# A change to a kernel

A Trainium2 kernel in raw Bass. Each change is traced through the code before it is run; then its result is given, and at the end why.

## The inputs

From the reference program:

~~~python
D_MODEL = 1024
BATCH = 1
SEQ = 256
DEPTH = 2
N_META = 16
CHUNK = 128
PAD = CHUNK
ROPE_THETA = 10000.0
EPS = 1e-6
LB_FLOOR = 1e-30
RET_HEADS = 4
RET_DK = 128
RET_DV = 256
HG_HEADS = 8
HG_DK = 128
HG_DV = 128
DA_HEADS = 8
DA_DH = 64
DA_DV = 2 * DA_DH
N_BRANCH = 3
BRANCH_WIDTH = 1024
D_FF = 2816
CONV_W = 3
Q_BLOCK = 128
MASK_VALUE = -1e30
RET_QK_W = RET_HEADS * RET_DK
RET_V_W = RET_HEADS * RET_DV
HG_K_W = HG_HEADS * HG_DK
HG_V_W = HG_HEADS * HG_DV
DA_QK_W = DA_HEADS * 2 * DA_DH
DA_V_W = DA_HEADS * DA_DV
IN_SPLITS = (RET_QK_W, RET_QK_W, RET_V_W, RET_V_W, HG_K_W, HG_K_W, HG_V_W, HG_V_W, DA_QK_W, DA_QK_W, DA_V_W, N_BRANCH * D_MODEL)
IN_WIDTH = sum(IN_SPLITS)
F32 = jnp.float32
N_EVEN = (DEPTH + 1) // 2
N_ODD = DEPTH // 2
MEM_LEN = 256
NORM_EPS = 1e-6
MLA_HEADS = 8
MLA_NOPE = 64
MLA_ROPE = 32
MLA_QK = MLA_NOPE + MLA_ROPE
MLA_V = 64
MLA_Q_RANK = 384
MLA_KV_RANK = 256
ROPE_BASE = 10000.0
RW_HEADS = 8
RW_HEAD = 64
RW_DIM = RW_HEADS * RW_HEAD
def setup_inputs(seed=0):
    out = dict(first_inputs(seed))
    for name, value in second_inputs(seed + 1).items():
        if name != "x":
            out[name + "_2"] = value
    return out
def setup_inputs(seed=0):
    import zlib
    import numpy as np
    out = dict(_drawn_inputs(seed))
    spreads = {}
    factors = {'da_subln_g': 2.749,
     'ffn_conv_b': 3.36,
     'mla_q_norm_2': 6.647,
     'mla_kv_norm_2': 3.754,
     'mla_q_hnorm_2': 7.172,
     'mla_k_hnorm_2': 7.194,
     'rw_a0_2': 2.961,
     'rw_ln_b_2': 6.118,
     'ssm_conv_b_2': 3.108,
     'xa_norm_x_2': 7.274,
     'xa_norm_mem_2': 5.133,
     'xa_q_hnorm_2': 8.0,
     'xa_k_hnorm_2': 6.944}
    for name, (base, spread) in spreads.items():
        noise = np.random.default_rng([zlib.crc32(name.encode()), seed]).standard_normal(out[name].shape)
        drawn = base * np.exp(spread * noise) if base else spread * noise
        out[name] = __import__('jax').numpy.asarray(drawn.astype(out[name].dtype))
    for name, factor in factors.items():
        out[name] = (out[name] * factor).astype(out[name].dtype)
    return out
~~~

## The kernel

This version passes the check below. Parts that the changes do not touch are left out, as marked.

~~~python
import math
from contextlib import ExitStack
import numpy as np
import concourse.bass as bass
from concourse import mybir
F32 = mybir.dt.float32
F32R = mybir.dt.float32r
I32 = mybir.dt.int32
U8 = mybir.dt.uint8
ALU = mybir.AluOpType
ACT = mybir.ActivationFunctionType
X = mybir.AxisListType.X
P = 128
NT = 272
NM = 16
PW = 25300
NS = 256
MLT, ADD, SUB, MAX, MIN = ALU.mult, ALU.add, ALU.subtract, ALU.max, ALU.min
TOK = [(0, 16), (16, 128), (144, 128)]
def vec_plan():
    names = []
    for li in range(2):
# ... lines 23 to 28 left out
    at, plan = 0, {}
# ... lines 30 to 33 left out
CONSTS = [("ident", 128), ("ones", 128), ("bones", 128), ("p1", 128), ("p2", 128), ("p3", 128), ("neg", 128),
          ("c1", NT), ("s1", NT), ("c2", NT), ("s2", NT), ("dm", 4 * NT), ("inv3", 1)]
MASKS = 17
def const_plan():
    at, plan = 0, {}
    for n, w in CONSTS:
        plan[n] = (at, w)
        at += w
    return plan, at
class Queue:
    def __init__(self, name, sem, chain):
        self.name, self.sem, self.chain, self.n, self.items = name, sem, chain, 0, []
    def __call__(self, fn, *waits, inc=True):
        w = [x for x in flat(waits)]
        if self.chain and self.n:
            w.append((self.sem, self.n))
        self.items.append((w, fn, self.sem if inc else None, 1))
        if inc:
            self.n += 1
        return (self.sem, self.n)
    @property
    def t(self):
        return (self.sem, self.n)
    def dma(self, out, in_, sem, *waits):
        self.items.append((list(flat(waits)), lambda e: e.dma_start(out, in_), sem, 16))
    def emit(self, eng):
        seen = {}
        for waits, fn, sem, by in self.items:
            for s, v in waits:
                if v > seen.get(id(s), 0):
                    eng.wait_ge(s, v)
                    seen[id(s)] = v
            ins = fn(eng)
            if sem is not None:
                ins.then_inc(sem, by)
def flat(x):
    for y in x:
        if y is None:
            continue
        if isinstance(y, list):
            yield from flat(y)
        else:
            yield y
def bc(ap, n):
    return ap.unsqueeze(len(ap.shape)).broadcast_to(list(ap.shape) + [n])
def build(nc, A, out_ap):
    plan = []
    with ExitStack() as ctx:
        _build(nc, A, out_ap, ctx, "l_", None, plan)
    with ExitStack() as ctx:
        _build(nc, A, out_ap, ctx, "", plan, [])
def _build(nc, A, out_ap, ctx, tag, blocks, seen_blocks):
    def sb(name, shape, dt=F32):
        return ctx.enter_context(nc.sbuf_tensor(tag + name, shape, dt))
    def sem(name):
        return ctx.enter_context(nc.semaphore(tag + name))
    PE = Queue("tensor", sem("s_pe"), False)
    V = Queue("vector", sem("s_v"), True)
    S = Queue("scalar", sem("s_a"), True)
    G = Queue("gpsimd", sem("s_g"), True)
    SY = Queue("sync", sem("s_sy"), False)
    NRAW, NHL = 3, 3
    raw = [sb(f"raw{i}", [P, 2048]) for i in range(NRAW)]
    rsem = [sem(f"s_raw{i}") for i in range(NRAW)]
    WH = [sb(f"wh{i}", [P, 1024], F32R) for i in range(NHL)]
    WL = [sb(f"wl{i}", [P, 1024], F32R) for i in range(NHL)]
    XH, XL = sb("xh", [P, 8, NT], F32R), sb("xl", [P, 8, NT], F32R)
# ... lines 101 to 107 left out
    TB = sb("tb", [P, 2, NT])
    lam_in = TB[:, :, :].rearrange("p a b -> p (a b)")[:, 0:512]
    rs = sb("rs", [P, 2, NT])
    BX = SQ = sb("bx", [P, 4, NT])
    RSb = sb("rsb", [P, 2 * 656])
    PB = sb("pbuf", [P, 2, 2 * NT])
    lbt = sb("lbt", [P, 6, 8])
    with nc.sbuf_tensor(tag + "pool", [P, PW], F32) as POOL:
        pass
    with nc.sbuf_tensor(tag + "hidh", [P, 22, NT], F32R) as HIDH, nc.sbuf_tensor(tag + "hidl", [P, 22, NT], F32R) as HIDL:
        pass
    with nc.sbuf_tensor(tag + "below", [P, 8192], F32), nc.sbuf_tensor(tag + "x2h", [P, 8, NS], F32R) as X2H, \
            nc.sbuf_tensor(tag + "x2l", [P, 8, NS], F32R) as X2L:
        pass
    def pv(at, shape, parts=P):
        n = int(np.prod(shape))
        assert at + n <= PW, (at, shape)
        v = POOL[0:parts, at:at + n]
        if len(shape) == 2:
            v = v.rearrange("p (a b) -> p a b", b=shape[1])
        if len(shape) == 3:
            v = v.rearrange("p (a b c) -> p a b c", b=shape[1], c=shape[2])
        return v
    banks = [ctx.enter_context(nc.psum_tensor(f"{tag}pb{i}", [P, 512], F32)) for i in range(8)]
    bfree = [None] * 8
    pnext = [0]
    def C(n, a=0, b=None):
        at, w = cplan[n]
        return cst[:, at + a:at + (w if b is None else b)]
    def vc(n, j=0, rows=(0, P)):
        at, w = plan[n]
        return vec[rows[0]:rows[1], at + j:at + j + 1]
# ... lines 140 to 142 left out
    def load(dst, src):
        S.dma(dst, src, s_in)
        nin[0] += 16
# ... lines 146 to 150 left out
    IN = (s_in, nin[0])
# ... lines 152 to 155 left out
    ONE = sm[:, 62:63]
    V(lambda e: e.memset(ONE, 1.0))
    V(lambda e: e.tensor_copy(msk[:, :, :], POOL[:, 2200:2200 + MASKS * P].rearrange("p (a b) -> p a b", b=P)), IN)
    rsfree = [None, None]
    bxfree = sqfree = [None] * 4
    tbfree = [None, None]
    def mm(out, l, r, a, z, *w, inc=None):
        return PE(lambda e: e.matmul(out, lhsT=l, rhs=r, start=a, stop=z, skip_group_check=True),
                  *w, inc=z if inc is None else inc)
    def tr(out, i, idn, *w, inc=True):
        return PE(lambda e: e.transpose(out, i, idn), *w, inc=inc)
    spent = [0.0]
    def width(o):
        n_ = 1
        for x in o.shape[1:]:
            n_ *= x
        return n_
    def cost(Q, o, times=1):
        spent[0] += (0.25 + width(o) / 1200) if Q is S else (0.13 + times * width(o) / 960)
    table = [None]
    def tables(f):
        if f in (ACT.Exp, ACT.Ln):
            if table[0] != "ln_exp":
                S.items.append(([], lambda e: e.preload_act_table_set("natural_log_exp_and_others"), None, 0))
                table[0] = "ln_exp"
        elif f in (ACT.Sigmoid, ACT.Sin):
            table[0] = "other"
    def tt(Q, o, a, b, op, *w):
        cost(Q, o)
        return Q(lambda e: e.tensor_tensor(o, a, b, op), *w)
    def ts(Q, o, a, s1, op0, s2=None, op1=None, *w):
        cost(Q, o)
        if op1 is None:
            return Q(lambda e: e.tensor_scalar(o, a, s1, None, op0), *w)
        return Q(lambda e: e.tensor_scalar(o, a, s1, s2, op0, op1), *w)
    def stt(o, a, s, b, op0, op1, *w):
        cost(V, o)
        return V(lambda e: e.scalar_tensor_tensor(out=o, in0=a, scalar=s, in1=b, op0=op0, op1=op1), *w)
    def act(o, i, f, *w, scale=1.0, bias=0.0, acc=None):
        tables(f)
        cost(S, o)
        if acc is None:
            return S(lambda e: e.activation(o, i, f, bias=bias, scale=scale), *w)
        return S(lambda e: e.activation(o, i, f, bias=bias, scale=scale, accum_out=acc), *w)
    def cp(Q, o, i, *w):
        cost(Q, o)
        if Q is S:
            return S(lambda e: e.activation(o, i, ACT.Copy), *w)
        return Q(lambda e: e.tensor_copy(o, i), *w)
    def rcp(o, i, *w):
        cost(V, o, 6)
        return V(lambda e: e.reciprocal(o, i), *w)
    def sigm(o, i, *w, scale=1.0):
        if scale < 0:
            t = ts(V, o, i, 44.0, MIN, None, None, *w)
        else:
            t = ts(V, o, i, -44.0, MAX, None, None, *w)
        act(o, o, ACT.Exp, t, scale=-scale)
        act(o, o, ACT.Ln, bias=ONE[0:o.shape[0]])
        return act(o, o, ACT.Exp, scale=-1.0)
    def rsqrt_mean(dst, src, n, eps, *w):
        act(dst, src, ACT.Ln, *w, scale=1.0 / n, bias=eps)
        return act(dst, dst, ACT.Exp, scale=-0.5)
    class Norm:
        def __init__(self, src, n, kt=8):
            self.src, self.n, self.kt, self.done, self.pending = src, n, kt, 0, []
        def push(self, k, w):
            sq = SQ[:, k % 4, 0:self.n]
            t = act(sq, self.src[:, k, :], ACT.Square, w, sqfree[k % 4])
            self.pending.append((k, sq, t))
        def sum(self, keep=0):
            while len(self.pending) > keep:
                k, sq, t = self.pending.pop(0)
                m = mm(banks[7][:, 0:self.n], C("ones"), sq, self.done == 0, self.done == self.kt - 1,
                       t, bfree[7] if self.done == 0 else None, inc=True)
                sqfree[k % 4] = m
                self.done += 1
                self.last = m
        def finish(self, dst, gname, w=None):
            self.sum()
            assert self.done == self.kt
            n_ = self.n
            t = rsqrt_mean(rs[:, 0, 0:n_], banks[7][:, 0:n_], self.kt * P, EPS6, self.last, V.t)
            bfree[7] = t
            out = []
            for k in range(self.kt):
                x = BX[:, k % 4, 0:n_]
                q = stt(x, self.src[:, k, :], vc(gname, k), rs[:, 0, 0:n_], MLT, MLT, t, bxfree[k % 4])
                out.append(split_x(k, x, n_, q, w))
                bxfree[k % 4] = out[-1]
            rsfree[0] = V.t
            return out
    def split_x(k, x, n_, *w, to=None):
        hi, lo = to or (XH, XL)
        a = act(hi[:, k, 0:n_], x, ACT.Copy, *w)
        return tt(V, lo[:, k, 0:n_], x, hi[:, k, 0:n_].bitcast(F32), SUB, a)
    def norm_now(src, n_, dst, gname, w):
        nm = Norm(src, n_)
        for k in range(8):
            nm.push(k, w)
            nm.sum(1)
        return nm.finish(dst, gname, w)
    pieces = []
    for bi, (src, kn, cn) in enumerate(blocks or []):
        pieces += [(bi, o, kn) for o in range(0, cn, P)]
    last_piece = {bi: i for i, (bi, _, _) in enumerate(pieces)}
    hlfree = [None] * NHL
    parted = []
    sent = [0]
    def send(bi):
        src, kn, cn = blocks[bi]
        i = bi % NRAW
        w_ = parted[last_piece[bi - NRAW]] if bi >= NRAW else (IN if bi == 0 else None)
        SY.dma(raw[i][:, 0:kn * cn].rearrange("p (k c) -> p k c", c=cn), src, rsem[i], w_)
    def part(upto):
        while len(parted) <= min(upto, len(pieces) - 1):
            g = len(parted)
            bi, o, kn = pieces[g]
            while sent[0] <= bi + NRAW - 1 and sent[0] < len(blocks) and (
                    sent[0] < NRAW or last_piece[sent[0] - NRAW] < g):
                send(sent[0])
                sent[0] += 1
            i, cn = bi % NRAW, blocks[bi][2]
            src = raw[i][:, 0:kn * cn].rearrange("p (k c) -> p k c", c=cn)[:, :, o:o + P]
            hi = WH[g % NHL][:, 0:kn * P].rearrange("p (k c) -> p k c", c=P)
            lo = WL[g % NHL][:, 0:kn * P].rearrange("p (k c) -> p k c", c=P)
            landed = (rsem[i], 16 * (bi // NRAW + 1))
            a = S(lambda e, hi=hi, src=src: e.activation(hi, src, ACT.Copy), landed, hlfree[g % NHL])
            parted.append(G(lambda e, lo=lo, src=src, hi=hi: e.tensor_tensor(lo, src, hi.bitcast(F32), SUB), a))
    taken = [0, 0]
    def take(Wv, k0, kn, c0, cn):
        seen_blocks.append((Wv[:, k0:k0 + kn, c0:c0 + cn], kn, cn))
        if blocks is not None:
            assert blocks[taken[0]][1:] == (kn, cn)
        taken[0] += 1
    def piece():
        g = taken[1]
        taken[1] += 1
        if blocks is not None:
            part(g + NHL - 1)
        return g, parted[g] if blocks is not None else None
    credit = [0.0]
    def step(bg, budget=None):
        if bg is None:
            return False
        credit[0] = min(credit[0], 0.0) + (1e9 if budget is None else budget)
        while credit[0] > 0:
            at_ = spent[0]
            try:
                next(bg)
            except StopIteration:
                credit[0] = 0.0
                return False
            credit[0] -= spent[0] - at_ + 0.05
            if budget is None:
                credit[0] = 0.0
        return True
    def project(W, KT, c0, cn, places, rhs, n, w, evac, bg=None, budget=None):
        Wv = W.rearrange("(k p) c -> p k c", p=P)
        chunks = [(k0, min(8, KT - k0)) for k0 in range(0, KT, 8)]
        bank = []
        for _ in places:
            bank.append(pnext[0] % 3)
            pnext[0] += 1
        for k0, kn in chunks:
            take(Wv, k0, kn, c0, cn)
        for k0, kn in chunks:
            for mi, place in enumerate(places):
                g, there = piece()
                b = bank[mi]
                o = banks[b][:, 0:n]
                hi, lo = WH[g % NHL], WL[g % NHL]
                for k in range(kn):
                    kk = k0 + k
                    xh, xl = rhs(kk)
                    wk = w[kk] if isinstance(w, list) and len(w) == KT else w
                    c = slice(k * P, (k + 1) * P)
                    mm(o, hi[:, c], xh, kk == 0, False, there, wk, bfree[b] if kk == 0 else None)
                    mm(o, hi[:, c], xl, False, False)
                    last = mm(o, lo[:, c], xh, False, kk == KT - 1, inc=k == kn - 1)
                hlfree[g % NHL] = last
                if k0 + kn == KT:
                    bfree[b] = evac(place, o, last)
                step(bg, 2.3 * kn / 8)
    def drain(bg):
        while step(bg):
            pass
    def copier(dst, w=None):
        turn = [0]
        def f(place, o, t):
            turn[0] += 1
            return cp(S if turn[0] % 2 else V, dst(place), o, t, w)
        return f
    def both():
        return [V.t, S.t]
    def linear(W, KT, c0, cn, rhs, n, w, evac, bg=None, base=0):
        for a in range(0, cn, 256):
            c = min(256, cn - a)
            project(W, KT, c0 + a, c, [base + (a + o) // P for o in range(0, c, P)], rhs, n, w, evac, bg)
    def token_major(dst, toks, n, w=None):
        pend = []
        def flush():
            while pend:
                j, x, t = pend.pop()
                b = pnext[0] % 3
                pnext[0] += 1
                o = 0
                outs = []
                for i, (t0, tn) in enumerate(toks):
                    m = tr(banks[b][0:tn, o:o + P], x[:, t0:t0 + tn], ident, t, bfree[b])
                    outs.append((i, tn, o))
                    o += P
                tbfree[j % 2] = m
                Q = S if j % 2 else V
                for i, tn, o in outs:
                    bfree[b] = cp(Q, dst[0:tn, i, j * P:(j + 1) * P], banks[b][0:tn, o:o + P], m, w)
        def f(place, o, t):
            flush()
            x = TB[:, place % 2, 0:n]
            r = cp(V if place % 2 else S, x, o, t, tbfree[place % 2])
            pend.append((place, x, r))
            return r
        f.flush = flush
        return f
    def linear_t(W, KT, c0, cn, rhs, n, w, dst, toks, bg=None, free=None):
        f = token_major(dst, toks, n, free)
        linear(W, KT, c0, cn, rhs, n, w, f, bg)
        f.flush()
    def attention(heads, maps, kd, qf, kf, vf, qtiles, ktiles, causal, ev, bufs, w, obase, lam=None, W3=None, bk=(3, 4, 5, 6, 7)):
        units = [(hh, qi) for hh in range(heads) for qi in range(len(qtiles))]
        e_dim = vf(0, 0).shape[1]
        nq_all = sum(q[1] for q in qtiles)
        pfree = [None, None]
# ... lines 389 to 391 left out
        for u in range(len(units) + 1):
            if u < len(units):
                hh, qi = units[u]
                q0, nq, nk = qtiles[qi]
                b0 = bk[0:maps] if u % 2 == 0 or maps == 2 else (bk[1],)
                ms = []
                for m in range(maps):
                    B = banks[b0[m]]
                    t = mm(B[0:nq, 0:nk], qf(hh, m)[:, q0:q0 + nq], kf(hh, m)[:, 0:nk], True, not causal,
                           w, bfree[b0[m]])
                    if causal:
                        t = mm(B[0:nq, nk - nq:nk], C("ident")[0:nq, 0:nq], C("neg")[0:nq, 0:nq], False, True)
                    ms.append((B, t))
                pb = bufs["P"][u % 2]
                st = sm[:, 32 + 8 * (u % 2):40 + 8 * (u % 2)]
# ... lines 407 to 423 left out
            if pend:
# ... lines 425 to 427 left out
                B = banks[bk[2]]
# ... lines 429 to 442 left out
                if qi == len(qtiles) - 1:
                    O = banks[bk[3 + hh % 2]]
# ... lines 445 to 459 left out
    tt(V, lbt[:, 0, :], vec[:, p1:p1 + 8], vec[:, p0:p0 + 8], SUB, IN)
    def logsig(dst, src, tmp, *w):
        a = act(tmp, src, ACT.Abs, *w)
        act(tmp, tmp, ACT.Exp, scale=-1.0)
        a = act(tmp, tmp, ACT.Ln, bias=ONE)
        return stt(dst, src, 0.0, tmp, MIN, SUB, a, *w)
# ... lines 466 to 485 left out
    PBV = [PB[:, i, :].rearrange("p (m k) -> p m k", m=2) for i in range(2)]
    class Off:
        def __init__(self, base, q0):
            self.base, self.q0 = base, q0
        def __getitem__(self, key):
            r, c = key
            return self.base[r, c.start - self.q0:c.stop - self.q0]
    def wts(q0s, sizes):
        out = []
        for i in range(2):
            o, row = 656 * i, []
            for q0, n in zip(q0s, sizes):
                row.append(Off(RSb[:, o:o + n], q0))
                o += n
            out.append(row)
        return out
    def rope(dst, src, perm, cc, ss, scale, w, bank, j, n=NT, rows=P):
        B = banks[bank]
        tmp = BX[0:rows, j, 0:n]
        t = mm(B[0:rows, 0:n], C(perm)[0:rows, 0:rows], src, True, True, w, bfree[bank])
        t = stt(tmp, B[0:rows, 0:n], scale, ss, MLT, MLT, t, bxfree[j])
        bfree[bank] = t
        stt(dst, src, scale, cc, MLT, MLT, w)
        bxfree[j] = tt(V, dst, dst, tmp, ADD)
        return bxfree[j]
    def rms_out(src, k, n, feat, bank, w, q, onesm=None, rows=P, eps=EPS6):
# ... lines 512 to 523 left out
    HQ, HK, HC = pv(0, [8, NT]), pv(2176, [8, NT]), pv(4352, [8, NT])
    WK = [pv(6528, [4, NT]), pv(7616, [4, NT])]
# ... lines 526 to 528 left out
    HV = pv(9216, [3, 1024])
    DV = pv(12288, [3, 1024])
    DQ, DK = pv(15360, [8, NT]), pv(17536, [8, NT])
    RQ, RK = pv(19712, [4, NT]), pv(20800, [4, NT])
    BH = pv(21888, [8, NT])
    MG = pv(0, [24, NT])
    HGR = pv(6528, [8, NT])
    RV = HV
    DO = DQ
    YB = pv(6528, [8, NT])
    RO = pv(12288, [8, NT])
    RG = DK
    LA = float(np.log(np.float32(1e-30)))
    def halves(x, t0, s, i):
        return x[:, :, t0:NT].rearrange("p h (b two s) -> p h b two s", two=2, s=s)[:, :, :, i, :]
# ... lines 544 to 577 left out
    def hgrn(li, w):
# ... lines 579 to 581 left out
        for half in range(2):
# ... lines 583 to 587 left out
            for lv in range(10):
                Wk = WK[lv % 2]
                if lv < 8:
# ... lines 591 to 598 left out
                    L = R = Wk
                    yield
                elif lv == 8:
# ... lines 602 to 607 left out
                    L = R = Wk
                else:
                    L, R = k_, q_
                    t = kdone
                if lv <= 6 or lv == 9:
                    mi = lv if lv <= 6 else 7
                    for (ti, (t0_, tn), at) in ((1, TOK[1], AT1), (2, TOK[2], AT2), (0, TOK[0], AT0)):
                        if ti == 0 and lv in (4, 5, 6):
                            continue
                        B = 3 + ti
# ... lines 618 to 629 left out
                else:
                    for hd in range(4):
                        B = 6 + hd // 2
# ... lines 633 to 638 left out
                yield
            atd = both()
            for hd in range(4):
                hh = 4 * half + hd
                b = 6 + hd % 2
                O = banks[b]
# ... lines 645 to 649 left out
                a = rms_out(lambda j: O[:, 0:NT], 1, NT, 128, 3, m, 0)
                bfree[b] = rsfree[0] = tt(V, BH[:, hh, :], O[:, 0:NT], rs[:, 0, :], MLT, a)
                yield
            atfree = m
    def retention(w):
        for hh in range(4):
            for buf in (RQ, RK):
                t = rope(buf[:, hh, :], buf[:, hh, :], "p1", C("c1"), C("s1"), 1.0, w, 3, 0)
            yield
            ps = []
            for ti, (t0, tn) in enumerate(TOK):
                B = banks[4 + ti]
                nq = NT - t0
                m = mm(B[0:tn, 0:nq], RK[:, hh, t0:t0 + tn], RQ[:, hh, t0:NT], True, True, t, bfree[4 + ti])
                o = (0, 272, 528)[ti]
                st = RSb[0:tn, o:o + nq]
                at, _ = cplan["dm"]
                dmv = cst[0:tn, at + hh * NT:at + hh * NT + nq]
                bfree[4 + ti] = tt(V, st, B[0:tn, 0:nq], dmv, MLT, m, PE.t if ti == 0 else None)
                ps.append(st)
            tv = V.t
            for e2 in range(2):
                bi = (7, 3)[e2]
                O = banks[bi]
                c = hh * 256 + e2 * 128
                for ti, (t0, tn) in enumerate(TOK):
                    m = mm(O[:, t0:NT], RV[0:tn, ti, c:c + P], ps[ti], ti == 0, ti == 2, tv, w, bfree[bi])
                bfree[bi] = cp(S, RO[:, 2 * hh + e2, :], O[:, 0:NT], m, w)
            a = rms_out(lambda j: RO[:, 2 * hh + j, :], 2, NT, 256, 4, S.t, 0)
            for e2 in range(2):
                rsfree[0] = tt(V, RO[:, 2 * hh + e2, :], RO[:, 2 * hh + e2, :], rs[:, 0, :], MLT, a)
            yield
    def diff_attn(li, w):
# ... lines 683 to 688 left out
        def ev(hh, o, t):
            a = rms_out(lambda j: o, 1, NT, 128, 5, t, 1)
            g = sm[:, 8 * li + 3:8 * li + 4]
            rsfree[1] = stt(DO[:, hh, :], o, g, rs[:, 1, :], MLT, MLT, a)
            return rsfree[1]
        yield from attention(
            8, 2, 64, lambda hh, m: DQ[64 * m:64 * m + 64, hh, :], lambda hh, m: DK[64 * m:64 * m + 64, hh, :],
            lambda hh, ki: DV[0:TOK[ki][1], ki, hh * P:(hh + 1) * P], [(144, 128, 272), (16, 128, 144), (0, 16, 16)],
            TOK, True, ev, {"P": PBV, "wT": wts([0, 16, 144], [272, 256, 128])}, [tr_, w, PE.t], lambda hh: 0,
            lam=lamv[li])
    def glu(w1, half, n, w, conv=None):
        GT, FT = pv(12000, [2, NT]), pv(12544, [4, NT])
        ff = [0]
        def taps(o, t, ch, dsts):
            cw, cb = conv
            t = act(dsts, o, ACT.Identity, t, scale=vc(cw, 3 * ch + 2), bias=vc(cb, ch))
            stt(dsts[:, 1:n], o[:, 0:n - 1], vc(cw, 3 * ch + 1), dsts[:, 1:n], MLT, ADD, t)
            return stt(dsts[:, 2:n], o[:, 0:n - 2], vc(cw, 3 * ch), dsts[:, 2:n], MLT, ADD)
        def tmp():
            ff[0] += 1
            return FT[:, ff[0] % 4, 0:n]
        def gate(place, o, t):
            g = GT[:, place % 2, 0:n]
            if conv:
                src = tmp()
                r = f = taps(o, t, place, src)
            else:
                src, f, r = o, t, None
            s_ = tmp()
            a = act(s_, src, ACT.Sigmoid, f, V.t)
            q = tt(V, g, src, s_, MLT, a)
            return r or q
        def val(place, o, t):
            g = GT[:, place % 2, 0:n]
            x = tmp()
            if conv:
                r = taps(o, t, half // P + place, x)
                q = tt(V, x, x, g, MLT)
            else:
                q = r = tt(V, x, o, g, MLT, t)
            return [r, split_x(place, x, n, q, to=(HIDH, HIDL))] and r
        for a in range(0, half, 256):
            c = min(256, half - a)
            js = [(a + o) // P for o in range(0, c, P)]
            project(w1, 8, a, c, js, rhs_n(n), n, w, gate)
            project(w1, 8, half + a, c, js, rhs_n(n), n, w, val)
        return V.t
    def rhs_n(n):
        return lambda k: (XH[:, k, 0:n], XL[:, k, 0:n])
    def add_to_h(n, nm):
        def f(place, o, t):
            nm.sum(1)
            r = tt(V, h[:, place, 0:n], h[:, place, 0:n], o, ADD, t)
            nm.push(place, r)
            return r
        return f
    names = (("rq", 512), ("rk", 512), ("rv", 1024), ("rg", 1024), ("hq", 1024), ("hf", 1024), ("hi", 1024),
             ("hg", 1024), ("dq", 1024), ("dk", 1024), ("dv", 1024), ("mg", 3072))
    at, off = {}, 0
    for nme, wd in names:
        at[nme] = off
        off += wd
    rhs = rhs_n(NT)
    def to(buf, w=None):
        return copier(lambda j: buf[:, j, :], w)
    d = norm_now(h, NT, None, "nm0", [IN])
    for li in range(2):
        W = A["w_in"][li]
        start = [V.t, PE.t, S.t] if li else None
        linear(W, 8, at["hf"], 1024, rhs, NT, d, to(HK, start))
        gp = hgrn_prep(li, both())
        linear(W, 8, at["hq"], 1024, rhs, NT, d, to(HQ), bg=gp)
        linear_t(W, 8, at["hi"], 1024, rhs, NT, d, HV, TOK, bg=gp)
        drain(gp)
        g1 = hgrn(li, both())
        linear(W, 8, at["dq"], 1024, rhs, NT, d, to(DQ), bg=g1)
        linear(W, 8, at["dk"], 1024, rhs, NT, d, to(DK), bg=g1)
        linear_t(W, 8, at["dv"], 1024, rhs, NT, d, DV, TOK, bg=g1)
        linear(W, 8, at["rq"], 512, rhs, NT, d, to(RQ), bg=g1)
        linear(W, 8, at["rk"], 512, rhs, NT, d, to(RK), bg=g1)
        drain(g1)
        hgd = [V.t, S.t, PE.t]
        g2 = diff_attn(li, hgd)
        linear(W, 8, at["hg"], 1024, rhs, NT, d, to(HGR, hgd), bg=g2)
        linear_t(W, 8, at["rv"], 1024, rhs, NT, d, RV, TOK, bg=g2, free=hgd)
        linear(W, 8, at["mg"], 3072, rhs, NT, d, to(MG, hgd), bg=g2)
        drain(g2)
        w2 = [V.t, S.t, PE.t]
        act(RO, HGR, ACT.Sigmoid, w2)
        for j in (16, 0, 8):
            g3 = act(MG[:, j:j + 8, :], MG[:, j:j + 8, :], ACT.Sigmoid)
        tt(V, HGR, HGR, RO, MLT, g3)
        g4 = tt(V, BH, BH, HGR, MLT)
        g5 = retention([w2, g4])
        linear(W, 8, at["rg"], 1024, rhs, NT, d, to(RG, w2), bg=g5)
        def branch(n_, src, first, bg, w):
            ws = [split_x(k, src[:, k, :], NT, w, PE.t) for k in range(8)]
            def ev_y(place, o, t):
                y = YB[:, place, :]
                if first:
                    return tt(V, y, o, MG[:, 8 * n_ + place, :], MLT, t, g3, w2)
                x = BX[:, 1, :]
                r = tt(V, x, o, MG[:, 8 * n_ + place, :], MLT, t, bxfree[1])
                bxfree[1] = tt(V, y, y, x, ADD)
                return r
            linear(A["w_branch"][li, n_], 8, 0, 1024, rhs, NT, ws, ev_y, bg=bg)
        branch(2, DO, True, g5, w2)
        branch(1, BH, False, g5, g4)
        drain(g5)
        for q in range(2):
            qs = slice(4 * q, 4 * q + 4)
            t = tt(V, RO[:, qs, :], RO[:, qs, :], RG[:, qs, :], MLT, S.t)
            a = act(RG[:, qs, :], RG[:, qs, :], ACT.Sigmoid, t)
            tt(V, RG[:, qs, :], RO[:, qs, :], RG[:, qs, :], MLT, a)
        branch(0, RG, False, None, V.t)
        ws = [split_x(k, YB[:, k, :], NT, V.t, PE.t) for k in range(8)]
        nm = Norm(h, NT)
        linear(A["w_out"][li], 8, 0, 1024, rhs, NT, ws, add_to_h(NT, nm))
        d = nm.finish(None, f"nf{li}", PE.t)
        t = glu(A["w_ffn_in"][li], 2816, NT, d, conv=(f"cw{li}", f"cb{li}"))
        nm = Norm(h if li == 0 else h[:, :, NM:NT], NT if li == 0 else NS)
        linear(A["w_ffn_out"][li], 22, 0, 1024, lambda k: (HIDH[:, k, :], HIDL[:, k, :]), NT, t, add_to_h(NT, nm))
        if li == 0:
            d = nm.finish(None, "nm1", PE.t)
    n = NS
# ... lines 814 to 817 left out
    for k in range(8):
        stt(H2[:, k, :], h[:, k, NM:NT], vc("nfin", k), rs[:, 0, 0:n], MLT, MLT, t, PE.t)
    cp(V, h[:, :, 0:n], H2)
    MEM = pv(PW - 2048, [8, NS])
# ... lines 822 to 828 left out
    UQ, UKV, LW = pv(13312, [3, 768]), pv(15616, [2, 1024]), pv(21504, [1024])
# ... lines 830 to 834 left out
    SW = (s_w, 80)
# ... lines 836 to 838 left out
    ts(V, T3[:, :], C3[:, :], float(1 / (2 * np.pi)), MLT, 12582912.0, ADD)
    ts(V, T3[:, :], T3[:, :], 12582912.0, SUB)
    c1 = 6.28125
    c2 = float(np.float32(np.round((2 * np.pi - c1) * 2 ** 21) / 2 ** 21))
# ... lines 843 to 846 left out
    act(S3[:, :], C3[:, :], ACT.Sin, V.t)
    act(C3[:, :], C3[:, :], ACT.Sin, scale=0.5)
    act(C3[:, :], C3[:, :], ACT.Square)
    ts(V, C3[:, :], C3[:, :], -2.0, MLT, 1.0, ADD, S.t)
# ... lines 851 to 859 left out
    def headnorm(src, dst, rows, feat, gain, w, q, bank, onesm=None, extra=1.0):
        a = rms_out(lambda j: src, 1, n, feat, bank, w, q, rows=rows, onesm=onesm)
        g = gain
        stt(dst, src, g, rs[0:rows, q, 0:n], MLT, MLT, a, w)
        rsfree[q] = V.t
        if extra != 1.0:
            ts(V, dst, dst, extra, MLT)
        return V.t
    def cross(i, nm):
        K_, V_, Q_, O_ = pv(2048, [4, NS]), pv(3072, [2, 512]), pv(4096, [4, NS]), pv(5120, [4, NS])
        wm = []
        for k in range(8):
            x = BX[:, k % 2, 0:n]
            t = ts(V, x, MEM[:, k, :], vc(f"xm{i}", k), MLT, None, None, V.t, PE.t, bxfree[k % 2])
            wm.append(split_x(k, x, n, t, PE.t))
            bxfree[k % 2] = wm[-1]
        def evk(place, o, t):
            return headnorm(o, K_[:, place, :], P, 128, vc(f"xk{i}"), t, place % 2, 3)
        linear(A["xa_wkv"][i], 8, 0, 512, rh, n, wm, evk)
        linear_t(A["xa_wkv"][i], 8, 512, 512, rh, n, wm, V_, TK2)
        d = nm.finish(None, f"xn{i}", PE.t)
        def evq(place, o, t):
            return headnorm(o, Q_[:, place, :], P, 128, vc(f"xq{i}"), t, place % 2, 3, extra=128 ** -0.5)
        linear(A["xa_wq"][i], 8, 0, 512, rh, n, d, evq)
        def ev(hh, o, t):
            return cp(S, O_[:, hh, :], o, t)
        g = attention(4, 1, 128, lambda hh, m: Q_[:, hh, :], lambda hh, m: K_[:, hh, :],
                      lambda hh, ki: V_[:, ki, hh * P:(hh + 1) * P], [(128, 128, 256), (0, 128, 256)], TK2, False, ev,
                      {"P": PBV, "wT": wts([0, 0], [256, 256])}, [V.t, S.t, PE.t], lambda hh: 0)
        drain(g)
        nm = Norm(h[:, :, 0:n], n)
        ws = [split_x(k, O_[:, k, :], n, both(), PE.t) for k in range(4)]
        linear(A["xa_wo"][i], 4, 0, 1024, rh, n, ws, add_to_h(n, nm))
        return nm
    def ffn(i, nm):
        d = nm.finish(None, f"fn{i}", PE.t)
        t = glu(A["ffn_w13"][i], 2816, n, d)
        nm = Norm(h[:, :, 0:n], n)
        if i == 1:
            nm.push = lambda k, w: None
            nm.sum = lambda keep=0: None
        linear(A["ffn_w2"][i], 22, 0, 1024, lambda k: (HIDH[:, k, 0:n], HIDL[:, k, 0:n]), n, t, add_to_h(n, nm))
        return nm
    w = [V.t, PE.t, S.t]
    d = norm_now(h[:, :, 0:n], n, None, "evn", w)
    CL = pv(0, [5, NS])
    CN = pv(1280, [5, NS])
    QH, KH, VH = pv(2560, [8, NS]), pv(4608, [8, NS]), pv(6656, [2, 512])
    MO = pv(7680, [8, NS])
    RR = pv(9728, [14, NS])
    WI = A["ev_w_in"]
    def ev_c(place, o, t):
        if place == 5:
            for hh in range(8):
                r = cp(V, KH[64:96, hh, :], o[64:96, :], t)
            return r
        return cp(S, CL[:, place, :], o, t)
    linear(WI, 8, 0, 640, rh, n, d, ev_c)
    project(WI, 8, 576, 128, [5], rh, n, d, ev_c)
    for (a0_, k_, gn, feat) in ((0, 3, "qn", 384), (3, 2, "kvn", 256)):
# ... lines 920 to 925 left out
        for k in range(k_):
            stt(CN[:, a0_ + k, :], CL[:, a0_ + k, :], vc(gn, k), rs[:, 0, 0:n], MLT, MLT, t)
    cnd = V.t
    def ev_rw(place, o, t):
        return cp(S if place % 2 else V, RR[:, place, :], o, t)
# ... lines 931 to 949 left out
    def mla_prep():
        w = both()
        for hh in range(8):
            for dst, gn, sc in ((QH, "qh", 96 ** -0.5), (KH, "kh", 1.0)):
                x = dst[0:96, hh, :]
                headnorm(x, x, 96, 96, vc(gn, 0, (0, 96)), w, 0, 4)
                rope(x, x, "p3", C3[:, :], S3[:, :], sc, V.t, 3, 0, n=n, rows=96)
            yield
    def ev_m(hh, o, t):
        r0 = 64 * (hh % 2)
        return cp(S, MO[r0:r0 + 64, hh // 2, :], o, t)
    def mla():
        yield from mla_prep()
        yield from attention(8, 1, 96, lambda hh, m: QH[0:96, hh, :], lambda hh, m: KH[0:96, hh, :],
                             lambda hh, ki: VH[:, ki, 64 * hh:64 * hh + 64], [(128, 128, 256), (0, 128, 128)], TK2, True,
                             ev_m, {"P": PBV, "wT": wts([0, 128], [256, 128])}, [V.t, S.t, PE.t],
                             lambda hh: 64 * (hh % 2))
# ... lines 967 to 972 left out
        tmp = BX[:, j % 4, 0:n]
# ... lines 974 to 977 left out
    XW, XG = RR[:, 12, :], RR[:, 13, :]
    CW, AA, GG, KK = pv(13312, [4, NS]), pv(14336, [4, NS]), pv(15360, [4, NS]), pv(16384, [4, NS])
# ... lines 980 to 999 left out
    TMP = pv(0, [4, NS])
# ... lines 1001 to 1003 left out
        V(lambda e, j=j: e.tensor_tensor_scan(CW[:, j, :], ONE.broadcast_to([P, n]), TMP[:, j, :], 0.0, MLT, ADD))
# ... lines 1005 to 1018 left out
    AR = pv(17408, [4, 512]).rearrange("p j (c x t) -> p j c x t", c=2, x=2)
    BT, KT_ = pv(19456, [4, NS]), pv(20480, [4, NS])
    VT = pv(21504, [2, 512])
    TK_ = pv(14336, [2, 512])
    UU = pv(7168, [1, 512])
    WW = pv(12800, [512])
    SS = lam_in[:, 0:256].rearrange("p (j v) -> p j v", j=4)
    EP, EM, EA = pv(1024, [4, NS]), pv(2048, [4, NS]), pv(3072, [4, NS])
# ... lines 1027 to 1054 left out
    for i, src in enumerate((BT, KT_)):
# ... lines 1056 to 1058 left out
    LR = pv(0, [8, 512])
    XX, XT, YY = pv(4096, [8, P]), pv(5120, [8, P]), pv(6144, [8, P])
    t = V(lambda e: e.memset(LR, 0.0), both())
    YO = pv(16384, [4, NS])
    for c in range(2):
# ... lines 1064 to 1093 left out
        for lv in range(1, 7):
            ys = []
            for q in range(2):
                hs = slice(4 * q, 4 * q + 4)
                B = 3 + q
# ... lines 1099 to 1103 left out
            for q in range(2):
                hs = slice(4 * q, 4 * q + 4)
                if lv < 6:
                    B = 5
# ... lines 1108 to 1158 left out
    for j in range(4):
# ... lines 1160 to 1163 left out
        a = rms_out(lambda jj: y, 1, n, 64, 4, V.t, 0, onesm=C("bones"), eps=EPSL)
        stt(y, y, vc("lng", j), rs[:, 0, 0:n], MLT, MLT, a)
        stt(T0_, R_[:, j, :], vc("rk", j), K1[:, j, :], MLT, MLT, PE.t)
        rsfree[0] = V.t
        m = mm(banks[3][:, 0:n], C("bones"), T0_, True, True, V.t)
        bfree[3] = tt(V, T1_, banks[3][:, 0:n], V1[:, j, :], MLT, m)
        stt(y, y, vc("lnb", j), T1_, ADD, ADD)
        tt(V, MO[:, 4 + j, :], y, GG[:, j, :], MLT)
    nm = Norm(h[:, :, 0:n], n)
    ws = [split_x(k, MO[:, k, :], n, both(), PE.t) for k in range(8)]
    linear(A["ev_w_out"], 8, 0, 1024, rh, n, ws, add_to_h(n, nm))
    nm = ffn(0, cross(0, nm))
    d = nm.finish(None, "odn", PE.t)
    Z, XC, BC = pv(0, [16, NS]), pv(4096, [16, NS]), pv(8192, [8, NS])
    CB = pv(10240, [4, 384])
    XTK = pv(11776, [2, 2048])
    DT, CUM = pv(15872, [NS], 32), pv(16128, [NS], 32)
    DTT, CUT = pv(16384, [2, 32]), pv(16448, [2, 32])
    MR = [pv(16512 + 384 * i, [384]) for i in range(4)]
    ER = [pv(18048 + 384 * i, [384]) for i in range(4)]
    WO = A["od_w_in"]
    def ev_dt(place, o, t):
        cp(V, CUM, o[96:128, :], t)
        t = ts(V, CUM, CUM, vc("sdt", 0, (0, 32)), ADD)
        r = t
        act(DT, CUM, ACT.Abs, t)
        act(DT, DT, ACT.Exp, scale=-1.0)
        a = act(DT, DT, ACT.Ln, bias=ONE[0:32])
        stt(DT, CUM, 0.0, DT, MAX, ADD, a)
        act(sm[0:32, 52:53], vc("sal", 0, (0, 32)), ACT.Exp, V.t)
        ts(V, sm[0:32, 53:54], sm[0:32, 52:53], -1.0, MLT, None, None, S.t)
        ts(V, CUM, DT, sm[0:32, 53:54], MLT)
# ... lines 1196 to 1206 left out
    def ev_x(place, o, t):
        j = place % 2
        dst = XC[:, place, :] if place < 16 else BC[:, place - 16, :]
        c = BX[:, j, 0:n]
        s_ = BX[:, 2 + j, 0:n]
        w4 = lambda q: vc("scw", 4 * place + q)
        ts(V, c, o, w4(3), MLT, vc("scb", place), ADD, t)
        for q in (1, 2, 3):
            r = stt(c[:, q:n], o[:, 0:n - q], w4(3 - q), c[:, q:n], MLT, ADD)
        a = act(s_, c, ACT.Sigmoid, r)
        tt(V, dst, c, s_, MLT, a)
        return r
    linear(WO, 8, 2048 + 2048, 1024, rh, n, d, ev_x, base=16)
    linear(WO, 8, 2048, 2048, rh, n, d, ev_x)
    bcd = both()
    for g in range(4):
        for st in range(2):
# ... lines 1224 to 1232 left out
    for ti in range(2):
        for q in range(4):
# ... lines 1235 to 1237 left out
            bfree[b] = cp(S if q % 2 else V, XTK[:, ti, 512 * q:512 * q + 512], banks[b][:, :], m)
    xtd = both()
    def ssd(w):
        mfree = [None] * 4
        for hh in range(32):
            g = hh // 8
            b = 3 + hh % 2
            E_, M_ = ER[hh % 4], MR[hh % 4]
            m = mm(banks[b][:, 0:n], C("ident")[0:32, hh:hh + 1].broadcast_to([32, P]), CUM, True, True, w, bfree[b])
            ts(V, E_[:, 0:n], banks[b][:, 0:n], CUT[:, 0, hh:hh + 1], SUB, 0.0, MIN, m, w)
            bfree[b] = t = ts(V, E_[:, n:384], banks[b][:, P:n], CUT[:, 1, hh:hh + 1], SUB, 0.0, MIN)
            a = act(E_, E_, ACT.Exp, t)
            stt(M_[:, 0:n], E_[:, 0:n], DTT[:, 0, hh:hh + 1], CB[:, g, 0:n], MLT, MLT, a, mfree[hh % 4])
# ... lines 1251 to 1257 left out
            if hh % 2:
                j = hh // 2
                bfree[bo] = stt(XC[:, j, :], XC[:, j, :], vc("sd", j), banks[bo][:, 0:n], MLT, ADD, m)
            if hh % 2:
                yield
    gs = ssd([cbd, xtd, dtd])
    linear(WO, 8, 0, 2048, rh, n, d, copier(lambda j: Z[:, j, :]), bg=gs)
    drain(gs)
    t = both()
    for j in range(16):
        s_ = BX[:, j % 2, 0:n]
        a = act(s_, Z[:, j, :], ACT.Sigmoid, t, bxfree[j % 2])
        tt(V, s_, s_, Z[:, j, :], MLT, a)
        bxfree[j % 2] = tt(V, XC[:, j, :], XC[:, j, :], s_, MLT)
    t = V.t
    ws = []
    for g in range(4):
        for j in range(4):
            a = act(Z[:, 4 * g + j, :], XC[:, 4 * g + j, :], ACT.Square, t)
        for j in range(4):
            m = mm(banks[3 + g % 2][:, 0:n], C("ones"), Z[:, 4 * g + j, :], j == 0, j == 3, a, bfree[3 + g % 2])
        a = rsqrt_mean(rs[:, g % 2, 0:n], banks[3 + g % 2][:, 0:n], 512, EPS6, m, V.t)
        bfree[3 + g % 2] = a
        for j in range(4):
            k = 4 * g + j
            x = XC[:, k, :]
            t = stt(x, x, vc("sgn", k), rs[:, g % 2, 0:n], MLT, MLT, a)
            ws.append(split_x(k % 8, x, n, t, PE.t, to=(XH, XL) if k < 8 else (X2H, X2L)))
    nm = Norm(h[:, :, 0:n], n)
    linear(A["od_w_out"], 16, 0, 1024, lambda k: (XH[:, k, 0:n], XL[:, k, 0:n]) if k < 8 else
           (X2H[:, k - 8, :], X2L[:, k - 8, :]), n, ws, add_to_h(n, nm))
    ffn(1, cross(1, nm))
    s_o = sem("s_o")
    SY.dma(out_ap.rearrange("p (k t) -> p k t", t=NS), h[:, :, 0:n], s_o, V.t)
    SY.items.append(([(s_o, 16)], lambda e: e.nop(), None, 0))
    if blocks is None:
        return
    block = ctx.enter_context(nc.Block())
    @block.sync
    def _(eng):
        SY.emit(eng)
    @block.tensor
    def _(eng):
        PE.emit(eng)
    @block.vector
    def _(eng):
        V.emit(eng)
    @block.scalar
    def _(eng):
        S.emit(eng)
    @block.gpsimd
    def _(eng):
        G.emit(eng)
def constants():
    plan, total = const_plan()
    c = np.zeros((P, total), np.float32)
    def put(name, a):
        a = np.asarray(a, np.float32)
        at, w = plan[name]
        c[0:a.shape[0], at:at + a.shape[1]] = a
    i = np.arange(P)
    put("ident", np.eye(P))
    put("ones", np.ones((P, P)))
    put("bones", (i[:, None] // 64 == i[None, :] // 64))
    def perm(size, first, half):
        m = np.zeros((P, P))
        for b in range(first, P if first == 0 else first + size, size):
            for j in range(half):
                m[b + half + j, b + j] = -1
                m[b + j, b + half + j] = 1
        return m
    put("p1", perm(128, 0, 64))
# ... lines 1330 to 1340 left out
    for hh in range(4):
        lg = np.log1p(-2.0 ** (-5.0 - hh))
        dm.append(np.where(gap >= 0, np.exp(lg * np.maximum(gap, 0)), 0.0) * 128 ** -0.5)
    put("dm", np.concatenate(dm, 1))
    inv3 = np.zeros((96, 1), np.float32)
# ... lines 1346 to 1360 left out
def kernel(**inputs):
# ... lines 1362 to 1364 left out
    I = {k: np.asarray(v) for k, v in inputs.items()}
    vplan, nv = vec_plan()
    vec = np.zeros((P, nv), np.float32)
    def put(name, a):
        a = np.asarray(a)
        at, w = vplan[name]
        a = a.reshape(-1, P) if a.size % P == 0 else a.reshape(1, -1)
        vec[0:a.shape[1], at:at + a.shape[0]] = a.T
# ... lines 1373 to 1385 left out
    for name, src in (("evn", "ev_norm_2"), ("qn", "mla_q_norm_2"), ("kvn", "mla_kv_norm_2"), ("qh", "mla_q_hnorm_2"),
                      ("kh", "mla_k_hnorm_2"), ("mu", "rw_mu_2"), ("w0", "rw_w0_2"), ("a0", "rw_a0_2"),
                      ("kk", "rw_k_k_2"), ("ka", "rw_k_a_2"), ("rk", "rw_r_k_2"), ("lng", "rw_ln_g_2"),
                      ("lnb", "rw_ln_b_2"), ("odn", "od_norm_2"), ("scb", "ssm_conv_b_2"), ("sdt", "ssm_dt_bias_2"),
                      ("sal", "ssm_a_log_2"), ("sgn", "ssm_gnorm_2")):
# ... lines 1391 to 1394 left out
    def fold(a):
        return a.T.reshape(8, P, -1).transpose(1, 0, 2).reshape(P, -1)
# ... lines 1397 to 1408 left out
    for name, a in arrays.items():
        a = np.ascontiguousarray(a)
        sent[f"in_{name}"] = a
        A[name] = nc.dram_tensor(f"in_{name}", a.shape, _mybir.dt.from_np(a.dtype), kind="ExternalInput").ap()
    out = nc.dram_tensor("outT", (P, 8 * NS), _mybir.dt.float32, kind="ExternalOutput").ap()
# ... lines 1414 to 1418 left out
~~~

## The check

Each version is built for the chip and then run in the instruction-level simulator with its race detector on. The run must end, and the outputs must be finite and agree with the reference within bounds. A version can fail by a data race, a semaphore race, a deadlock, NaN or inf, wrong values, a read of memory that it has not written, or a refusal by the build. The simulator fills memory that was never written with NaN and refuses most reads of bytes that still belong to an earlier tile.

## Change 1, to the kernel above

~~~diff
--- before.py
+++ after.py
@@ -241,14 +241,32 @@
             for k in range(self.kt):
                 x = BX[:, k % 4, 0:n_]
                 q = stt(x, self.src[:, k, :], vc(gname, k), rs[:, 0, 0:n_], MLT, MLT, t, bxfree[k % 4])
+                rsfree[0] = q
                 out.append(split_x(k, x, n_, q, w))
                 bxfree[k % 4] = out[-1]
-            rsfree[0] = V.t
+            flush_x()
             return out
     def split_x(k, x, n_, *w, to=None):
+        flush_x()
         hi, lo = to or (XH, XL)
+        tok = []
         a = act(hi[:, k, 0:n_], x, ACT.Copy, *w)
-        return tt(V, lo[:, k, 0:n_], x, hi[:, k, 0:n_].bitcast(F32), SUB, a)
+        late.append((tok, lo[:, k, 0:n_], x, hi[:, k, 0:n_].bitcast(F32), a))
+        return tok
+    late = []
+    def flush_x():
+        while late:
+            tok, lo, x, hi, a = late.pop(0)
+            tok.append(tt(V, lo, x, hi, SUB, a))
+    def split_all(src, n_, *w):
+        kt, out = src.shape[1], []
+        hk = kt // 2
+        acts = []
+        for k in range(0, kt, hk):
+            acts.append(act(XH[:, k:k + hk, 0:n_], src[:, k:k + hk, :], ACT.Copy, *w))
+        for i, k in enumerate(range(0, kt, hk)):
+            out += [tt(V, XL[:, k:k + hk, 0:n_], src[:, k:k + hk, :], XH[:, k:k + hk, 0:n_].bitcast(F32), SUB, acts[i])] * hk
+        return out
     def norm_now(src, n_, dst, gname, w):
         nm = Norm(src, n_)
         for k in range(8):
@@ -295,6 +313,7 @@
             part(g + NHL - 1)
         return g, parted[g] if blocks is not None else None
     credit = [0.0]
+    ended = set()
     def step(bg, budget=None):
         if bg is None:
             return False
@@ -304,6 +323,7 @@
             try:
                 next(bg)
             except StopIteration:
+                if blocks is not None and id(bg) not in ended: ended.add(id(bg)); print("  ended at", taken[1])
                 credit[0] = 0.0
                 return False
             credit[0] -= spent[0] - at_ + 0.05
@@ -338,8 +358,10 @@
                     bfree[b] = evac(place, o, last)
                 step(bg, 2.3 * kn / 8)
     def drain(bg):
+        a_ = spent[0]
         while step(bg):
             pass
+        if blocks is not None: print("drain", round(spent[0] - a_, 1), "at piece", taken[1])
     def copier(dst, w=None):
         turn = [0]
         def f(place, o, t):
@@ -697,41 +719,60 @@
             TOK, True, ev, {"P": PBV, "wT": wts([0, 16, 144], [272, 256, 128])}, [tr_, w, PE.t], lambda hh: 0,
             lam=lamv[li])
     def glu(w1, half, n, w, conv=None):
-        GT, FT = pv(12000, [2, NT]), pv(12544, [4, NT])
-        ff = [0]
-        def taps(o, t, ch, dsts):
+        GT, FT = pv(12000, [2, NT]), pv(12544, [6, NT])
+        ff, ffree = [0], [None] * 6
+        rest = []
+        def second():
+            flush_x()
+            while rest:
+                rest.pop(0)()
+        def taps(o, t, ch, dsts, free):
             cw, cb = conv
-            t = act(dsts, o, ACT.Identity, t, scale=vc(cw, 3 * ch + 2), bias=vc(cb, ch))
+            t = act(dsts, o, ACT.Identity, t, free, scale=vc(cw, 3 * ch + 2), bias=vc(cb, ch))
             stt(dsts[:, 1:n], o[:, 0:n - 1], vc(cw, 3 * ch + 1), dsts[:, 1:n], MLT, ADD, t)
             return stt(dsts[:, 2:n], o[:, 0:n - 2], vc(cw, 3 * ch), dsts[:, 2:n], MLT, ADD)
         def tmp():
             ff[0] += 1
-            return FT[:, ff[0] % 4, 0:n]
+            i = ff[0] % 6
+            return i, FT[:, i, 0:n]
         def gate(place, o, t):
             g = GT[:, place % 2, 0:n]
-            if conv:
-                src = tmp()
-                r = f = taps(o, t, place, src)
-            else:
-                src, f, r = o, t, None
-            s_ = tmp()
-            a = act(s_, src, ACT.Sigmoid, f, V.t)
-            q = tt(V, g, src, s_, MLT, a)
-            return r or q
+            if not conv:
+                i, s_ = tmp()
+                a = act(s_, o, ACT.Sigmoid, t, ffree[i])
+                q = ffree[i] = tt(V, g, o, s_, MLT, a)
+                second()
+                return q
+            k, src = tmp()
+            f = taps(o, t, place, src, ffree[k])
+            second()
+            def fin():
+                i, s_ = tmp()
+                a = act(s_, src, ACT.Sigmoid, f, ffree[i])
+                ffree[i] = ffree[k] = tt(V, g, src, s_, MLT, a)
+            rest.append(fin)
+            return f
         def val(place, o, t):
             g = GT[:, place % 2, 0:n]
-            x = tmp()
+            k, x = tmp()
             if conv:
-                r = taps(o, t, half // P + place, x)
+                r = taps(o, t, half // P + place, x, ffree[k])
+                second()
                 q = tt(V, x, x, g, MLT)
             else:
-                q = r = tt(V, x, o, g, MLT, t)
-            return [r, split_x(place, x, n, q, to=(HIDH, HIDL))] and r
+                q = r = tt(V, x, o, g, MLT, t, ffree[k])
+                second()
+            def part_x():
+                ffree[k] = split_x(place, x, n, q, to=(HIDH, HIDL))
+            rest.append(part_x)
+            return r
         for a in range(0, half, 256):
             c = min(256, half - a)
             js = [(a + o) // P for o in range(0, c, P)]
             project(w1, 8, a, c, js, rhs_n(n), n, w, gate)
             project(w1, 8, half + a, c, js, rhs_n(n), n, w, val)
+        second()
+        flush_x()
         return V.t
     def rhs_n(n):
         return lambda k: (XH[:, k, 0:n], XL[:, k, 0:n])
@@ -782,7 +823,7 @@
         g5 = retention([w2, g4])
         linear(W, 8, at["rg"], 1024, rhs, NT, d, to(RG, w2), bg=g5)
         def branch(n_, src, first, bg, w):
-            ws = [split_x(k, src[:, k, :], NT, w, PE.t) for k in range(8)]
+            ws = split_all(src, NT, w, PE.t)
             def ev_y(place, o, t):
                 y = YB[:, place, :]
                 if first:
@@ -801,7 +842,7 @@
             a = act(RG[:, qs, :], RG[:, qs, :], ACT.Sigmoid, t)
             tt(V, RG[:, qs, :], RO[:, qs, :], RG[:, qs, :], MLT, a)
         branch(0, RG, False, None, V.t)
-        ws = [split_x(k, YB[:, k, :], NT, V.t, PE.t) for k in range(8)]
+        ws = split_all(YB, NT, V.t, PE.t)
         nm = Norm(h, NT)
         linear(A["w_out"][li], 8, 0, 1024, rhs, NT, ws, add_to_h(NT, nm))
         d = nm.finish(None, f"nf{li}", PE.t)
@@ -873,6 +914,7 @@
             t = ts(V, x, MEM[:, k, :], vc(f"xm{i}", k), MLT, None, None, V.t, PE.t, bxfree[k % 2])
             wm.append(split_x(k, x, n, t, PE.t))
             bxfree[k % 2] = wm[-1]
+        flush_x()
         def evk(place, o, t):
             return headnorm(o, K_[:, place, :], P, 128, vc(f"xk{i}"), t, place % 2, 3)
         linear(A["xa_wkv"][i], 8, 0, 512, rh, n, wm, evk)
@@ -888,7 +930,7 @@
                       {"P": PBV, "wT": wts([0, 0], [256, 256])}, [V.t, S.t, PE.t], lambda hh: 0)
         drain(g)
         nm = Norm(h[:, :, 0:n], n)
-        ws = [split_x(k, O_[:, k, :], n, both(), PE.t) for k in range(4)]
+        ws = split_all(O_, n, both(), PE.t)
         linear(A["xa_wo"][i], 4, 0, 1024, rh, n, ws, add_to_h(n, nm))
         return nm
     def ffn(i, nm):
@@ -1170,7 +1212,7 @@
         stt(y, y, vc("lnb", j), T1_, ADD, ADD)
         tt(V, MO[:, 4 + j, :], y, GG[:, j, :], MLT)
     nm = Norm(h[:, :, 0:n], n)
-    ws = [split_x(k, MO[:, k, :], n, both(), PE.t) for k in range(8)]
+    ws = split_all(MO, n, both(), PE.t)
     linear(A["ev_w_out"], 8, 0, 1024, rh, n, ws, add_to_h(n, nm))
     nm = ffn(0, cross(0, nm))
     d = nm.finish(None, "odn", PE.t)
@@ -1283,6 +1325,7 @@
             x = XC[:, k, :]
             t = stt(x, x, vc("sgn", k), rs[:, g % 2, 0:n], MLT, MLT, a)
             ws.append(split_x(k % 8, x, n, t, PE.t, to=(XH, XL) if k < 8 else (X2H, X2L)))
+    flush_x()
     nm = Norm(h[:, :, 0:n], n)
     linear(A["od_w_out"], 16, 0, 1024, lambda k: (XH[:, k, 0:n], XL[:, k, 0:n]) if k < 8 else
            (X2H[:, k - 8, :], X2L[:, k - 8, :]), n, ws, add_to_h(n, nm))
~~~

### Trace

1. The diff, hunk by hunk.
 - `Norm.finish`: `rsfree[0] = q` inside the loop, with `flush_x()` at the end. Touches BX slots k%4, rs, XH/XL.
 - `split_x`: ScalarE writes the high part at once. The VectorE subtraction goes on `late`, and a list `tok`, empty at first, is returned.
 - `split_all`: two wide copies and two wide subtractions into XH/XL.
 - `ended` and two prints: no device effect.
 - `glu`: FT grows from 4 to 6 slots, with `ffree`, `rest`, `second`, `fin` and `part_x`.
 - `branch`, YB, `O_` and `MO` use `split_all`.
 - `cross` and the 16-tile split near the end gain `flush_x()`.

2. Can an empty `tok` be used as a wait and silently order nothing? `Queue.__call__` evaluates `flat(waits)` at once, so a list filled later adds no wait. Every reader must therefore come after the flush. In `finish`, trip 0 does stt 0, act 0 and late 0. Trip 1 does stt 1, then `split_x` flushes late 0 (tok 0 is filled) and issues act 1. At trip 4 stt writes BX slot 0 with `bxfree[0]` = tok 0, filled at trip 1. Trip 7 takes slot 3 with tok 3, filled at trip 4. The last entry, tok 7, is filled by the closing `flush_x()` before `return out`. `project` reads `w[kk]` later, and `flat` recurses into the inner list. Closed.

3. BX and SQ are one buffer, and `bxfree = sqfree` is one list. `Norm.push` may wait on a tok stored there, but all are filled by the end of `finish`. The subtraction waits for its act, so its token covers both readers of x. Holds.

4. Is `rsfree[0] = q` too early? rs is read only by the stt of each trip, and the last assignment is the eighth stt. The subtractions do not read rs. The line `rsqrt_mean(rs[:, 0, 0:n_], ..., V.t)` also waits on all of VectorE. Closed.

5. High and low tiles against old PE reads: the act waits on `w` (PE.t at the later calls), and the deferred subtraction waits on that act, so the low tile is also written after PE. VectorE is a chained queue (`w.append((self.sem, self.n))`), which orders it among its own instructions by semaphore. That is the wait the Trainium skill's VectorE page demands for a same-engine read after write.

6. `cross`: BX[:, k%2]. Trip 2 rewrites slot 0 with `bxfree[0]` = tok 0, filled when `split_x(1)` ran. tok 7 is filled by the added `flush_x()` before `linear` takes `wm`. The Norm passed in still has squares 6 and 7 pending in slots 2 and 3. Slots 0 and 1 do not touch them.

7. `split_all`: for kt=8, hk=4, ranges 0:4 and 4:8, and `out` has 2·4 = 8 entries. For `O_`, kt=4, hk=2 and 4 entries. So `len(w) == KT` holds in `project` for 8, 8, 4 and 8. Shapes: `XH[:, 0:4, 0:272]` against a source of [128,4,272], or 256 wide with `O_` and `MO`. All operands are SBUF, starting at partition 0. Three-dimensional operands on ScalarE already occur in `act(RO, HGR, ...)`, and a three-dimensional bitcast in `part`. Sources: DO waits w2; BH waits g4, the product that wrote it; RG and YB wait V.t; `O_` and `MO` wait both engines. PE.t guards XH. The pair is numerically the same split.

8. `glu` with conv, slots by hand. ff counts 1, 2, ... modulo 6.
 - gate 0: src slot 1, taps; `second` empty; fin 0 queued.
 - gate 1: src slot 2, taps; `second` runs fin 0: s_ slot 3, GT[0] written, ffree[3]=ffree[1].
 - val 0: x slot 4, taps; `second` runs fin 1: slot 5, GT[1] written, ffree[5]=ffree[2]; then x·GT[0].
 - val 1: x slot 0, taps; `second` runs part 0 (act; ffree[4]=tok empty); then x·GT[1].
 - gate 2: slot 1 with ffree[1]; `second` flushes late 0 (ffree[4] filled) and runs part 1 (ffree[0] empty).
 - gate 3: slot 2; `second` flushes late 1 (ffree[0] filled), then fin 2 in slot 3.
 - val 2 then takes slot 4 and val 3 slot 0, both filled. Six slots per four calls, so the pattern repeats exactly.

9. Does a reader of a gate see a half-made gate? val 0 reads GT[0], written by fin 0 earlier on the same chained queue; val 1 reads GT[1], from fin 1 during val 0. fin 2 overwrites GT[0] during gate 3, after val 0's product on VectorE. Only VectorE touches GT. The closures capture locals of each call, so the slot indices do not drift.

10. Dropping V.t from the sigmoid: it now waits `f` and `ffree[i]`. `f` is the last tap into src; `ffree[i]` is the product that read s_ last. taps' act waits `ffree[k]`, the last VectorE reader, while the sigmoid that also read src is on the chained ScalarE and precedes that product. Covered.

11. PSUM release: conv gate returns f, the last stt reading `o`; it waits for the act that read `o` too. The non-conv gate returns the product, which also waits for its sigmoid. val returns its last reader. Deferred work never reads `o`, so a bank may be reused safely.

12. Non-conv: slots 1, 2 (gates), 3, 4 (vals), 5, 0, 1, 2, ... val 0's tok for slot 3 is empty at val 1 and filled at gate 2; the slot returns at gate 4. val 1's slot 4 is filled at gate 3 and returns at gate 5. Fine.

13. Last trip: 2816/256 = 11, all full. After val 21, rest holds part 21 and late holds part 20. `second()` flushes 20 and issues 21's act; `flush_x()` issues its subtraction. `return V.t` therefore covers HIDH and HIDL, including the last tile.

14. FT growth: 12544 + 6·272 = 14176, below PW 25300. HIDL ends at 2·22·272 = 11968 in the overlaid range (if the two land at POOL's base) and GT at 12544. In the layers the added words 13632 to 14176 lie in RO, dead after the RG products; the first glu act waits a PE matmul that waits on the norm's VectorE tokens. In `ffn` they lie where CW or XTK were, also consumed. UQ at 13312 already overlapped the old FT; its load's waits are in left-out lines, but any VectorE token taken there covers every FT access, since each ScalarE read precedes a VectorE one.

15. The 16-tile split: XC tiles are distinct, later squares read other groups, and `flush_x()` precedes `linear`. No late entry survives any visible caller. Any other caller in left-out lines cannot be judged.

16. Deadlock: every wait uses a token issued earlier, so the generation order is a valid schedule. Background generators call neither `split_x` nor `glu` in the printed lines; `cost` charges `spent` alike in both builds and `take` is called only from `project`, so `credit` and the block plan stay equal in both builds.

17. The riskiest new access is the rewrite of FT slot 0 or 4 through a tok filled late. It is closed by `flush_x()` leading `second()`, which runs at least once between deferral and reuse. No fault was found, so a pass is forecast; the remaining risk lies in left-out lines.

Verdict before the run: it passes the check (chance of passing: 90 in 100).

### Result

The version passed the check.

## Why change 1 passed

A near version failed with a data race:

~~~text
RaceCondition: Single-core race (core 0)
WRITE(pool) without proper synchronization with prior op READ(pool) which is DVE instruction #664, but this WRITE is only synchronized with DVE instructions through #663.
Prior Instruction I-22089 : DVE TensorTensor wait:S[s_v]>=663 out=[dt.float32r@hidl_set:[[5984, 128], [1, 272]]] in=[dt.float32@pool_set+13632:[[25300, 128], [1, 272]], dt.float32@hidh_set:[[5984, 128], [1, 272]]] op=AluOpType.subtract  update:S[s_v]++1
[cut]
~~~

From that version to this one:

~~~diff
--- before.py
+++ after.py
@@ -721,5 +721,5 @@
     def glu(w1, half, n, w, conv=None):
         GT, FT = pv(12000, [2, NT]), pv(12544, [6, NT])
-        ff = [0]
+        ff, ffree = [0], [None] * 6
         rest = []
         def second():
@@ -727,40 +727,43 @@
             while rest:
                 rest.pop(0)()
-        def taps(o, t, ch, dsts):
+        def taps(o, t, ch, dsts, free):
             cw, cb = conv
-            t = act(dsts, o, ACT.Identity, t, scale=vc(cw, 3 * ch + 2), bias=vc(cb, ch))
+            t = act(dsts, o, ACT.Identity, t, free, scale=vc(cw, 3 * ch + 2), bias=vc(cb, ch))
             stt(dsts[:, 1:n], o[:, 0:n - 1], vc(cw, 3 * ch + 1), dsts[:, 1:n], MLT, ADD, t)
             return stt(dsts[:, 2:n], o[:, 0:n - 2], vc(cw, 3 * ch), dsts[:, 2:n], MLT, ADD)
         def tmp():
             ff[0] += 1
-            return FT[:, ff[0] % 6, 0:n]
+            i = ff[0] % 6
+            return i, FT[:, i, 0:n]
         def gate(place, o, t):
             g = GT[:, place % 2, 0:n]
             if not conv:
-                s_ = tmp()
-                a = act(s_, o, ACT.Sigmoid, t, V.t)
-                q = tt(V, g, o, s_, MLT, a)
+                i, s_ = tmp()
+                a = act(s_, o, ACT.Sigmoid, t, ffree[i])
+                q = ffree[i] = tt(V, g, o, s_, MLT, a)
                 second()
                 return q
-            src = tmp()
-            f = taps(o, t, place, src)
+            k, src = tmp()
+            f = taps(o, t, place, src, ffree[k])
             second()
             def fin():
-                s_ = tmp()
-                a = act(s_, src, ACT.Sigmoid, f)
-                tt(V, g, src, s_, MLT, a)
+                i, s_ = tmp()
+                a = act(s_, src, ACT.Sigmoid, f, ffree[i])
+                ffree[i] = ffree[k] = tt(V, g, src, s_, MLT, a)
             rest.append(fin)
             return f
         def val(place, o, t):
             g = GT[:, place % 2, 0:n]
-            x = tmp()
+            k, x = tmp()
             if conv:
-                r = taps(o, t, half // P + place, x)
+                r = taps(o, t, half // P + place, x, ffree[k])
                 second()
                 q = tt(V, x, x, g, MLT)
             else:
-                q = r = tt(V, x, o, g, MLT, t)
+                q = r = tt(V, x, o, g, MLT, t, ffree[k])
                 second()
-            rest.append(lambda: split_x(place, x, n, q, to=(HIDH, HIDL)))
+            def part_x():
+                ffree[k] = split_x(place, x, n, q, to=(HIDH, HIDL))
+            rest.append(part_x)
             return r
         for a in range(0, half, 256):
~~~

The riskiest place is the FT ring in `glu`. A `val` tile is last read by its subtraction, which now runs late, and ScalarE's `taps` then rewrites that slot. Two lines keep it right. `ffree[k] = split_x(...)` with `free` passed to the act makes that act wait for the subtraction. `flush_x()` at the head of `second()` fills the returned list before the slot comes round.

The near version lacked the wait: its act took only `t`. The message names #664, a subtract into `hidl_set` that reads `pool_set+13632`. 12544 + 4·272 = 13632, so this is slot 4, the first `val` tile. The writer is not printed; it is likely the `taps` act of val 2, the next user of slot 4. The ScalarE chain last waited on `f` of gate 2, in fin 2's sigmoid. That tap is the VectorE instruction just before #664, which fits "only synchronized with DVE instructions through #663".

In the kernel before the change, each sigmoid waited for `V.t`, and the ScalarE chain carried that wait to later acts. The deciding rule comes from the message: a write must be synchronized with the earlier read of the same bytes.

On a chip. No chip run of this version is shown, and a pass in the simulator leaves that open.

The trace in hindsight. The forecast was right. Step 8 decided it: it puts val 0 in slot 4 and val 2 in slot 4 again, with `ffree[4]` filled at gate 2, and step 17 names exactly that rewrite. The near version's run failed on slot 4. Recounted: the slot sequence 1, 2, 3, 4, 5, 0, the end of FT at 14176, the 11 trips, the pending squares 6 and 7, and the list lengths all agree. The pass settles, for the simulator, the reuse of the added FT words in step 14 and the other callers of `split_x` in step 15; both rested partly on left-out lines.

To carry over. When the last read of a ring slot is deferred and a broad wait such as `V.t` is dropped, trace each slot to its next writer on the other engine. Check that this writer waits on the deferred reader's token and that the token is filled before the wait is recorded.
